# A change to a kernel

A Trainium2 kernel in Tile. Each change is traced through the code before it is run; then its result is given, and at the end why.

## The reference

~~~python
import jax, jax.numpy as jnp
from jax import lax
import numpy as np
D_MODEL = 1024
BATCH = 1
SEQ = 512
DEPTH = 1
HEAD_DIM = 64
N_FOX_HEADS = 8
N_SB_HEADS = 8
FOX_WIDTH = N_FOX_HEADS * HEAD_DIM
SB_WIDTH = N_SB_HEADS * HEAD_DIM
IN_COLS = 3 * FOX_WIDTH + N_FOX_HEADS + 3 * SB_WIDTH + 2 * D_MODEL
D_FF = 2816
CONV_WIDTH = 3
Q_BLOCK = 128
LN_EPS = 1e-5
N_MOD = 6
DEEPNORM_ALPHA = (2.0 * DEPTH) ** 0.25
DEEPNORM_BETA = (8.0 * DEPTH) ** -0.25
ATTN_SCALE = HEAD_DIM ** -0.5
kernel_name = "fox_stickbreak_gated_hybrid_deepnorm_adaln"
def _split_points():
    cols = [FOX_WIDTH] * 3 + [N_FOX_HEADS] + [SB_WIDTH] * 3 + [D_MODEL] * 2
    return [int(v) for v in np.cumsum(cols)[:-1]]
def _layer_norm(x, g, b):
    xf = x.astype(jnp.float32)
    mu = jnp.mean(xf, axis=-1, keepdims=True)
    var = jnp.mean(jnp.square(xf - mu), axis=-1, keepdims=True)
    y = (xf - mu) * lax.rsqrt(var + LN_EPS)
    return (y * g.astype(jnp.float32) + b.astype(jnp.float32)).astype(x.dtype)
def _to_heads(t, n_heads):
    b, s, _ = t.shape
    return t.reshape(b, s, n_heads, HEAD_DIM).transpose(0, 2, 1, 3)
def _merge_heads(t):
    b, h, s, d = t.shape
    return t.transpose(0, 2, 1, 3).reshape(b, s, h * d)
def _blocks(t):
    b, h, s = t.shape[:3]
    nb = s // Q_BLOCK
    t = t.reshape((b, h, nb, Q_BLOCK) + t.shape[3:])
    return jnp.moveaxis(t, 2, 0)
def _unblocks(t):
    nb, b, h, qb, d = t.shape
    return jnp.moveaxis(t, 0, 2).reshape(b, h, nb * qb, d)
def _forgetting_attention(q, k, v, log_f):
    s_len = q.shape[2]
    cum = jnp.cumsum(log_f, axis=-1)
    kpos = jnp.arange(s_len)
    def block(args):
        qi, cqi, bi = args
        qpos = bi * Q_BLOCK + jnp.arange(Q_BLOCK)
        logits = (jnp.einsum('bhqd,bhkd->bhqk', qi, k).astype(jnp.float32) * ATTN_SCALE
                  + cqi[..., None] - cum[:, :, None, :])
        causal = kpos[None, :] <= qpos[:, None]
        logits = jnp.where(causal, logits, -jnp.inf)
        p = jax.nn.softmax(logits, axis=-1)
        return jnp.einsum('bhqk,bhkd->bhqd', p.astype(v.dtype), v)
    nb = s_len // Q_BLOCK
    out = lax.map(block, (_blocks(q), _blocks(cum), jnp.arange(nb, dtype=jnp.int32)))
    return _unblocks(out)
def _stick_breaking_attention(q, k, v):
    s_len = q.shape[2]
    kpos = jnp.arange(s_len)
    def block(args):
        qi, bi = args
        qpos = bi * Q_BLOCK + jnp.arange(Q_BLOCK)
        z = jnp.einsum('bhqd,bhkd->bhqk', qi, k).astype(jnp.float32) * ATTN_SCALE
        strict = kpos[None, :] < qpos[:, None]
        log_beta = jax.nn.log_sigmoid(z)
        log_one_minus = jnp.where(strict, jax.nn.log_sigmoid(-z), 0.0)
        rest = lax.cumsum(log_one_minus, axis=3, reverse=True) - log_one_minus
        a = jnp.where(strict, jnp.exp(log_beta + rest), 0.0)
        return jnp.einsum('bhqk,bhkd->bhqd', a.astype(v.dtype), v)
    nb = s_len // Q_BLOCK
    out = lax.map(block, (_blocks(q), jnp.arange(nb, dtype=jnp.int32)))
    return _unblocks(out)
def _causal_depthwise_conv(h, w, b):
    s_len = h.shape[1]
    hp = jnp.pad(h, ((0, 0), (CONV_WIDTH - 1, 0), (0, 0)))
    out = b
    for tap in range(CONV_WIDTH):
        out = out + hp[:, tap:tap + s_len, :] * w[tap]
    return out
def setup_inputs(seed: int = 0) -> dict:
    key = jax.random.key(seed)
    ks = jax.random.split(key, 17)
    f32 = jnp.float32
    d = D_MODEL
    nrm = lambda k, shape, s: jax.random.normal(k, shape, f32) * s
    return {
        "x": nrm(ks[0], (BATCH, SEQ, d), 1.0),
        "c": nrm(ks[1], (BATCH, d), 1.0),
        "w_ada": nrm(ks[2], (d, N_MOD * d), 0.1 * d ** -0.5),
        "b_ada": nrm(ks[3], (N_MOD * d,), 0.01),
        "w_in": nrm(ks[4], (d, IN_COLS), d ** -0.5),
        "b_forget": jnp.linspace(1.0, 5.0, N_FOX_HEADS, dtype=f32) + nrm(ks[5], (N_FOX_HEADS,), 0.1),
        "w_fox_proj": nrm(ks[6], (FOX_WIDTH, d), FOX_WIDTH ** -0.5),
        "w_sb_proj": nrm(ks[7], (SB_WIDTH, d), SB_WIDTH ** -0.5),
        "w_o": nrm(ks[8], (d, d), DEEPNORM_BETA * d ** -0.5),
        "ln1_g": 1.0 + nrm(ks[9], (d,), 0.02),
        "ln1_b": nrm(ks[10], (d,), 0.02),
        "w_up": nrm(ks[11], (d, 2 * D_FF), d ** -0.5),
        "conv_w": nrm(ks[12], (CONV_WIDTH, 2 * D_FF), CONV_WIDTH ** -0.5),
        "conv_b": nrm(ks[13], (2 * D_FF,), 0.01),
        "w_down": nrm(ks[14], (D_FF, d), DEEPNORM_BETA * D_FF ** -0.5),
        "ln2_g": 1.0 + nrm(ks[15], (d,), 0.02),
        "ln2_b": nrm(ks[16], (d,), 0.02),
    }
def reference(x, c, w_ada, b_ada, w_in, b_forget, w_fox_proj, w_sb_proj, w_o,
              ln1_g, ln1_b, w_up, conv_w, conv_b, w_down, ln2_g, ln2_b):
    for _ in range(DEPTH):
        mod = c @ w_ada + b_ada
        sh1, sc1, gt1, sh2, sc2, gt2 = [m[:, None, :] for m in jnp.split(mod, N_MOD, axis=-1)]
        u = x * (1.0 + sc1) + sh1
        proj = u @ w_in
        q_a, k_a, v_a, f_a, q_b, k_b, v_b, g_a, g_b = jnp.split(proj, _split_points(), axis=-1)
        log_f = jax.nn.log_sigmoid((f_a + b_forget).astype(jnp.float32)).transpose(0, 2, 1)
        y_fox = _merge_heads(_forgetting_attention(
            _to_heads(q_a, N_FOX_HEADS), _to_heads(k_a, N_FOX_HEADS), _to_heads(v_a, N_FOX_HEADS), log_f))
        y_sb = _merge_heads(_stick_breaking_attention(
            _to_heads(q_b, N_SB_HEADS), _to_heads(k_b, N_SB_HEADS), _to_heads(v_b, N_SB_HEADS)))
        merged = jax.nn.sigmoid(g_a) * (y_fox @ w_fox_proj) + jax.nn.sigmoid(g_b) * (y_sb @ w_sb_proj)
        attn_out = merged @ w_o
        x = _layer_norm(DEEPNORM_ALPHA * x + (1.0 + gt1) * attn_out, ln1_g, ln1_b)
        u2 = x * (1.0 + sc2) + sh2
        h = _causal_depthwise_conv(u2 @ w_up, conv_w, conv_b)
        h_gate, h_val = jnp.split(h, 2, axis=-1)
        ffn_out = (jax.nn.silu(h_gate) * h_val) @ w_down
        x = _layer_norm(DEEPNORM_ALPHA * x + (1.0 + gt2) * ffn_out, ln2_g, ln2_b)
    return x
_drawn_inputs = setup_inputs
def setup_inputs(seed=0):
    import zlib
    import numpy as np
    out = dict(_drawn_inputs(seed))
    spreads = {}
    factors = {'b_ada': 6.635,
     'ln1_g': 2.728,
     'ln1_b': 2.798,
     'conv_b': 8.0,
     'ln2_g': 2.859,
     'ln2_b': 2.858}
    for name, (base, spread) in spreads.items():
        noise = np.random.default_rng([zlib.crc32(name.encode()), seed]).standard_normal(out[name].shape)
        drawn = base * np.exp(spread * noise) if base else spread * noise
        out[name] = __import__('jax').numpy.asarray(drawn.astype(out[name].dtype))
    for name, factor in factors.items():
        out[name] = (out[name] * factor).astype(out[name].dtype)
    return out
~~~

## The kernel

This version passes the check below. Parts that the changes do not touch are left out, as marked.

~~~python
from contextlib import ExitStack
import concourse.bass as bass
import concourse.tile as tile
from concourse import mybir
from concourse.masks import make_identity
from concourse._compat import with_exitstack
F32 = mybir.dt.float32
F32R = mybir.dt.float32r
BF16 = mybir.dt.bfloat16
AF = mybir.ActivationFunctionType
ALU = mybir.AluOpType
AX = mybir.AxisListType
PSUM = bass.MemoryType.PSUM
P = 128
T = 512
D = 1024
KT = D // P
NB = T // P
DFF = 2816
FT = DFF // P
FP = FT // 2
H = T // 2
# ... lines 23 to 27 left out
NG = 5
PAIRS = [(1, p) for p in range(4)] + [(0, p) for p in range(4)]
TILES = [(c, p) for p in range(1, 8) for c in "qk"]
TILES += [("sb", j) for j in range(NG, KT)] + [("fox", j) for j in range(KT)]
NZ = 58
LOADS = 5
# ... lines 34 to 40 stand in the diff
WARM = 14
CUT = 5
FILL = (15, 18, 18), (11, 11, 11)
@with_exitstack
def layer_kernel(ctx: ExitStack, tc: tile.TileContext, out, xT, x, cT, crow, wa0, wa1, bcol, bgt, w1, wct, wv, bf,
                 wp, wo, lncol, lnrow, wup, cwb, wdp):
    nc = tc.nc
    ctx.enter_context(tc.manual_schedule(engines={nc.sync.engine}))
# ... lines 49 to 58 stand in the diff
    def nm(s):
        cnt[0] += 1
        return f"{s}_{cnt[0]}"
    def bank():
        return pp.tile([P, 512], F32, name=nm("ps"), tag="ps")
    def paced(start, after):
        d = mybir.DependencyInfo(mybir.DependencyClass.Sync, mybir.DependencyReason.DATA)
        tc.add_manual_dep(start.ins, after.ins.name, d, reason="paced")
    def const(shape, dt, s):
        return cons.tile(shape, dt, name=s, tag=s)
    def fl(ap):
        return ap.bitcast(F32)
    def hi_of(o, i, scale=1.0):
# ... lines 72 to 78 stand in the diff
    cTs = const([P, KT], F32, "cTs")
    bcols = const([P, 4, KT], F32, "bcols")
    bcd = S.dma_start(bcols, bcol)
    warm = early.tile([P, 512], BF16, name="warm", tag="warm")
    V.memset(warm, 0.0)
    ident = const([P, P], F32, "ident")
    ones = const([P, P], F32, "ones")
    G.memset(ones, 1.0)
    sgt = const([P, 1], F32, "sgt")
    with tc.issue_after(bcd.ins):
        S.activation(sgt, ones[:, 0:1], AF.Sigmoid)
# ... lines 90 to 102 stand in the diff
    modc = const([P, 4, KT], F32, "modc")
    modr = const([P, 4, KT, 2], F32, "modr")
    def z(dt, s, shape=(P, 512)):
        return zp.tile(list(shape), dt, name=nm(s), tag="z", bufs=NZ)
    def mm3(ps, wh, wl, ah, al, first, last):
        PE.matmul(ps, wh, ah, start=first, stop=False)
        PE.matmul(ps, wh, al, start=False, stop=False)
        return PE.matmul(ps, wl, ah, start=False, stop=last)
    items = []
    state = {"load": 0, "proc": 0}
    def add_item(src, proc, cols=1024):
        items.append([src, proc, cols, None, None])
        return len(items) - 1
# ... lines 116 to 122 stand in the diff
                nc.sync.dma_start(it[3][:, c : c + w], src)
                c += w
            if len(it) > 5:
                G.dma_start(it[3], it[5], accum_op=ALU.add)
            state["load"] += 1
            while state["proc"] <= state["load"] - LOADS:
                process()
        while state["proc"] < min(len(items), i + 1 + ahead):
            process()
        return items[i][4]
    def process():
        it = items[state["proc"]]
        if state["proc"] < EARLY:
            with tc.issue_after(state["k" if state["proc"] else "after"].ins):
                it[4] = it[1](it[3])
        else:
            it[4] = it[1](it[3])
        state["proc"] += 1
    def split_proc(r, cols=1024):
        h = stg.tile([P, 1024], F32R, name=nm("wh"), tag="wh", bufs=WBUFS)
        l = stg.tile([P, 1024], F32R, name=nm("wl"), tag="wl", bufs=WBUFS)
        state["hi"] = S.activation(h[:, 0:cols], r[:, 0:cols], AF.Copy)
# ... lines 145 to 147 left out
    grp = [bank() for _ in range(8)]
    pend = {}
    fpad = early.tile([P, KT, P], F32R, name="fpad", tag="fpad")
    G.memset(fl(fpad), 0.0)
    PE.matmul(grp[0], ones[0:1, :], cbr, start=True, stop=True)
    S.activation(cbc[:, 512:1024], grp[0], AF.Copy)
    for n in range(WARM):
        PE.matmul(grp[5], warm[:, 0:P], warm, start=True, stop=True)
    def mod_sum(w, col, wt, c, e):
        o = modr[:, w, col, e : e + 1]
        return V.scalar_tensor_tensor(wt[:, c], wt[:, c], 1.0, cbc[:, c], ALU.mult, ALU.mult, accum_out=o)
    def mod_col(w, col, wt):
        mod_sum(w, col, wt, slice(0, D), 0)
        b, o = bcols[:, w, col : col + 1], modc[:, w, col : col + 1]
        return V.tensor_tensor(o, modr[:, w, col, 0:1], b, ALU.add)
    def first_load(j):
        wa = [early.tile([P, D], F32, name=nm("wa"), tag="wa", bufs=5) for _ in range(2)]
        r = stg.tile([P, 1024], F32, name=nm("raw"), tag="raw", bufs=LOADS)
# ... lines 166 to 183 left out
    def first_acc(j):
        wa = pend[j][0]
        if j == 0:
# ... lines 187 to 192 left out
            for q in range(2):
                raw = modr[:, q, j, :]
                state["modc"] = V.scalar_tensor_tensor(modc[:, q, j : j + 1], raw[:, 0:1], raw[:, 1:2], bcols[:, q, j : j + 1], ALU.add, ALU.add)
        else:
            mod_col(0, j, wa[0])
            state["modc"] = mod_col(1, j, wa[1])
    def first_split(j):
        r = pend[j][2]
        h = stg.tile([P, 1024], F32R, name=nm("wh"), tag="wh", bufs=WBUFS)
        l = stg.tile([P, 1024], F32R, name=nm("wl"), tag="wl", bufs=WBUFS)
# ... lines 203 to 213 left out
    def first_mod(j):
# ... lines 215 to 217 left out
        u = state["u"] = S.activation(a, xt, AF.Identity, bias=sh, scale=sc)
        if j:
            h, l, r = pend[j][2:]
            with tc.issue_after(state["modc"].ins):
                state["after"] = lo_of(l[:, 0:W1C], r[:, 0:W1C], h[:, 0:W1C])
            with tc.issue_after(u.ins):
                u = state["u"] = S.activation(xt, xt, AF.Identity, bias=sh, scale=sc)
            with tc.issue_after(state["after"].ins):
                state["after"] = lo_of(b, xt, a)
        else:
            h, l, r = pend[j][2:]
            ts = V.tensor_scalar(xt, xt, sc, sh, ALU.mult, ALU.add)
            with tc.issue_after(ts.ins):
                ts = lo_of(l[:, 0:384], r[:, 0:384], h[:, 0:384])
            with tc.issue_after(ts.ins):
                state["after"] = lo_of(b, xt, a)
        with tc.issue_after(u.ins), tc.issue_after(state["after"].ins):
            first_pad(j)
        uh.append(a)
        ul.append(b)
# ... lines 238 to 244 left out
    def first_mm(j, gs):
        ops = [(g, n, m) for g in gs for n, m in enumerate(first_ops(j, g))]
        if j < KT - 1:
            ops.sort(key=lambda o: o[1] + 3 * (o[0] == 7))
        for g, n, (w, u) in ops:
# ... lines 250 to 255 left out
    for j in range(KT):
        if j + 2 < KT:
            first_load(j + 2)
        if j + 1 < KT:
            with tc.issue_after(state["u"].ins):
                first_split(j + 1)
            with tc.issue_after(state["after"].ins):
# ... lines 263 to 271 left out
    st0.close()
    st2 = ExitStack()
    att = st2.enter_context(tc.tile_pool(name="att", bufs=1, reuse_waits="tile"))
# ... lines 275 to 277 left out
    for e in ptc:
        for t in e:
            G.memset(fl(t[:, 0:128]), 0.0)
    s2t = [att.tile([68, 512], F32R, name=f"s2_{i}", tag=f"s2_{i}") for i in range(4)]
    m2t = [att.tile([68, 512], F32R, name=f"m2_{i}", tag=f"m2_{i}") for i in range(4)]
    for t in s2t:
        G.memset(fl(t[64:68, :]), 1.0)
        G.memset(fl(t[64:66, :]), -1.0)
    for t in m2t:
        G.memset(fl(t[64:68, :]), 0.0)
    chi = att.tile([NH, 2, 512], F32R, name="chi", tag="chi")
    fq = [z(F32, "fq", (NH, 512)) for i in range(2)]
    def forget_evac():
        S.activation(fq[0], grp[7][64 : 64 + NH, :], AF.Copy)
# ... lines 292 to 305 left out
    gated = []
# ... lines 307 to 318 left out
    def idx(br, h):
# ... lines 320 to 366 left out
    def vgroup(br, q, n):
        if q == 0:
            vbk[br] = [bank() for _ in range(NB)]
        ps = vbk[br]
# ... lines 371 to 374 left out
        for k, j in kj:
# ... lines 376 to 380 left out
            if k == KT - 1:
                for half in range(2):
                    v_evac(br, j, half, ps[j])
            yield 3
    def proj(n, after):
        ps = bank()
        h, l = weights(n)
# ... lines 388 to 392 left out
    def stage_a(br, h):
        d = hd[(br, h)]
        bk = [bank(), bank(), bank()]
# ... lines 396 to 401 left out
        def mask(i):
            b, o = OFS[i]
            if br == 0:
                PE.matmul(bk[b][:, o + i * P : o + i * P + P], identb, mska, start=False, stop=True)
# ... lines 406 to 414 left out
        if br == 0:
            sm = att.tile([P, 12], F32, name=nm("sm"), tag="sm", bufs=3)
            for i in (0, 2, 1, 3):
                b, o = OFS[i]
                c = slice(o, o + (i + 1) * P)
                V.tensor_reduce(sm[:, i : i + 1], bk[b][:, c], AX.X, ALU.max, negate=True)
                S.activation(pt[b][:, c], bk[b][:, c], AF.Exp, bias=sm[:, i : i + 1], accum_out=sm[:, 4 + i : 5 + i])
# ... lines 422 to 426 left out
        else:
            for b in (0, 2, 1):
                w = SEG[b][-1][1]
                om = z(F32, "om")
                S.activation(om[:, 0:w], bk[b][:, 0:w], AF.Sigmoid, scale=-1.0)
                d["last"] = S.activation(pt[b][:, 0:w], bk[b][:, 0:w], AF.Sigmoid)
                G.memset(pt[b][:, SEG[b][0][1] - 1 : w : 384], 0.0)
                for s, e in SEG[b]:
                    d0 = om[:, s + 1 : e][:, ::-1]
                    V.tensor_tensor_scan(d0, d0, dg[:, 513 - (e - s) : 512][:, ::-1], 0.0, ALU.mult, ALU.max)
                    G.tensor_tensor(pt[b][:, s : e - 1], pt[b][:, s : e - 1], om[:, s + 1 : e], ALU.mult)
        d["pt"] = pt
        scored.add(idx(br, h))
        if br == 0 and h + 4 < NH:
            decay_rows(h + 4)
        if br == 1 and h >= 4 and gated:
            decay_rows(h - 4)
    TRL = (((0, 0), (0, 1), (0, 2), (0, 3)), ((1, 1), (1, 2), (1, 3)), ((3, 3), (2, 2), (2, 3)))
    def stage_b(br, h):
# ... lines 446 to 449 left out
        for e, lst in enumerate(TRL):
            bk = bank()
            w = len(lst) * P
            for q, (j, i) in enumerate(lst):
# ... lines 454 to 461 left out
            d["ph"].append(ph)
            d["pl"].append(pl)
    AVL = ((0, 0, 0, 0, 512), (1, 1, 0, 128, 384), (2, 2, 256, 256, 256), (3, 2, 0, 256, 256))
    yf, yh, yl = {}, {}, {}
    def stage_c(br, h):
        d = hd.pop((br, h))
        ps = bank()
        for a, src in enumerate((d["ph"], d["pl"])):
            for j, e, so, to, w in AVL:
                PE.matmul(ps[:, to : to + w], v_part(br, h, j), src[e][:, so : so + w], start=a == 0 and j == 0, stop=a == 1 and j == 3)
# ... lines 472 to 476 left out
        S.activation(tmp[a, :], ps[b, :], AF.Copy)
        V.tensor_tensor(yf[p][a, :], ps[a, :], tmp[a, :], ALU.add)
# ... lines 479 to 482 left out
    def gt_tile(i):
        t = cons.tile([P, D], F32, name=f"gt{i}", tag="gt")
        nc.sync.dma_start(t, bgt[i : i + 1, :].broadcast_to([P, D]))
        return t
    gt = [None, None]
    ada_st = {}
    def ada_proc(n):
        def f(r):
            if 8 <= n < 24:
                mod_col(2 + (n - 8) // 8, n % 8, r)
                return
            g, q = n // 4, n % 4
            if q == 0:
                ada_st[g] = z(F32, "ac2")
                V.tensor_scalar_mul(ada_st[g], r[:, 0:512], cTs[:, 0:1])
            acc = ada_st[g]
            for e in range(2):
                k = 2 * q + e
                if k > 0:
                    V.scalar_tensor_tensor(acc, r[:, e * 512 : (e + 1) * 512], cTs[:, k : k + 1], acc, ALU.mult, ALU.add)
        return f
    def ada_split(g, n):
        weights(n, 0)
        acc = ada_st[g]
        ah, al = z(F32R, "ach"), z(F32R, "acl")
        hi_of(ah, acc)
        lo_of(al, acc, ah)
        ada_st[g] = ah, al
        yield 0
    def ada_sum(g):
        ah, al = ada_st.pop(g)
        ps = bank()
        i = 0 if g < 2 else 1
        if gt[i] is None:
            gt[i] = gt_tile(i)
        PE.matmul(ps, onesr, ah, start=True, stop=False)
        PE.matmul(ps, onesr, al, start=False, stop=True)
        t = gt[i][:, (g % 2) * 512 : (g % 2 + 1) * 512]
        V.scalar_tensor_tensor(t, ps, 1.0, t, ALU.add, ALU.add)
        yield 4
    sg, ma, wps = {}, {}, {}
    def gate_after(br, j):
        def f(ps):
            sg[(br, j)] = z(F32, "sg")
            S.activation(sg[(br, j)], ps, AF.Sigmoid)
        return f
    def bproj(br, j, n, after):
        ps = bank()
        h, l = weights(n)
# ... lines 532 to 536 left out
        V.tensor_tensor(m, ps, m, ALU.mult)
        after(m)
    woh, wol = [], []
    def wo_proc(r):
        G.tensor_tensor(r, r, gt[0], ALU.mult)
        h = [z(F32R, "woh") for _ in range(2)]
        l = [z(F32R, "wol") for _ in range(2)]
        for e in range(2):
            c = slice(e * 512, (e + 1) * 512)
            hi_of(h[e], r[:, c])
# ... lines 547 to 557 stand in the diff
        for e in range(2):
            c = slice(e * 512, (e + 1) * 512)
            state["last"] = S.activation(h[e], r[:, c], AF.Copy)
            lo_of(l[e], r[:, c], h[e])
        return h, l
    def split_cols(cols):
        def f(r):
            return split_proc(r, cols)
        return f
# ... lines 567 to 569 left out
    def add_ada(n=1):
        for _ in range(n):
            if skip[0]:
                skip[0] -= 1
            elif adas[0] < 32:
                add_item(wa1[adas[0]], ada_proc(adas[0]))
                adas[0] += 1
                if adas[0] in (4, 8):
                    stream.append((ada_split, (adas[0] // 4 - 1, len(items) - 1)))
                    sums.append([len(stream) + 3, adas[0] // 4 - 1])
    marks = {}
    seq = PAIRS
    def add_proj(n, after):
        stream.append((proj, (add_item(wct[TILES.index(n)], split_proc), after)))
        flush_sum(len(stream))
    def flush_sum(n):
        if sums and n >= sums[0][0]:
            stream.append((ada_sum, (sums.pop(0)[1],)))
    wpi = {}
    def add_bproj(br, j, after):
        if j % 2 == 0:
            wpi[br] = add_item(wp[br, j // 2], split_proc)
        stream.append((bproj, (br, j, wpi[br], after)))
    def add_pair(p):
        br, pr = seq[p]
        for c, ev in (("q", q_evac), ("k", k_evac)):
            if (c, p) in TILES:
                add_proj((c, p), lambda ps, ev=ev: ev(br, pr, ps))
                marks[(p, c)] = len(stream)
                add_ada(p > 1)
    def add_values(br, ada):
        for j in range(4):
            late = br == 0 and j == 2
            n = add_item(wv[br, j], v_proc if late else split_proc)
            if late:
                vfi.append(n)
            stream.append((vgroup, (br, j, n)))
            add_ada(ada)
    def add_gate(br, j):
        add_proj(("sb" if br == 1 else "fox", j), gate_after(br, j))
        add_ada()
    gb = list(range(NG, KT))
# ... lines 612 to 621 left out
    add_gate(1, gb.pop(0))
    add_pair(5)
    marks["y1"] = len(stream)
    bj = list(range(KT))
    for p, nb in (6, 3), (7, 5):
        add_pair(p)
# ... lines 628 to 634 stand in the diff
            G.tensor_tensor(m, m, ma[j], ALU.add)
            a, b = z(F32R, "mh"), z(F32R, "ml")
            hi_of(a, m)
            lo_of(b, m, a)
            mh.append(a)
            ml.append(b)
        return f
    wos = [0]
    def add_wo():
        if wos[0] < KT:
            add_item(wo[wos[0]], wo_proc)
            wos[0] += 1
    for j in range(3):
        add_gate(0, j)
    marks["y0"] = len(stream)
# ... lines 650 to 655 stand in the diff
            add_gate(0, j + 3)
    skip[0] = 0
    add_ada(32 - adas[0])
    while wos[0] < KT:
        add_wo()
    last_wo = len(items) - 1
# ... lines 662 to 675 left out
    def fill_to(mark):
        while cur["n"] < mark:
# ... lines 678 to 694 left out
    for n, (b, h) in enumerate(heads):
# ... lines 696 to 710 left out
            fill(9)
        stage_c(b, h)
        if n == 7:
            lim[0] = marks["y0"]
        if n == 15:
# ... lines 716 to 722 stand in the diff
    u2l = u2p.tile([P, KT, 512], F32R, name="u2l", tag="u2l")
    lnc = const([P, 2, KT], F32, "lnc")
    nc.sync.dma_start(lnc, lncol)
    gm = const([P, KT], F32, "gm")
    bm = const([P, KT], F32, "bm")
    V.scalar_tensor_tensor(gm, lnc[:, 0, :], -0.5, modc[:, 3, :], ALU.mult, ALU.mult)
    V.tensor_tensor(bm, lnc[:, 1, :], modc[:, 3, :], ALU.mult)
    V.tensor_tensor(bm, bm, modc[:, 2, :], ALU.add)
    epsc = const([P, 1], F32, "epsc")
    G.memset(epsc, EPS)
    def ln_stats(st):
        mv = cons.tile([P, 8], F32, name=nm("mv"), tag="mv", bufs=2)
        V.bn_aggr(mv[:, 0:2], st)
        v, s, y, t = mv[:, 2:3], mv[:, 3:4], mv[:, 4:5], mv[:, 5:6]
        S.activation(s, mv[:, 1:2], AF.Sqrt, bias=epsc)
        V.tensor_scalar_add(v, mv[:, 1:2], EPS)
        V.reciprocal(y, s)
        V.scalar_tensor_tensor(t, y, y, v, ALU.mult, ALU.mult)
        V.scalar_tensor_tensor(y, t, -3.0, y, ALU.add, ALU.mult)
        return mv[:, 0:1], y
    def ln_row(n):
        t = [z(F32, "lnr") for _ in range(2)]
        for e in range(2):
            nc.sync.dma_start(t[e], lnrow[n : n + 1, e * 512 : (e + 1) * 512].broadcast_to([P, 512]))
        if n % 2 == 0:
            for e in range(2):
                S.activation(t[e], t[e], AF.Copy, scale=-0.5 * ALPHA)
        else:
            for e in range(2):
                S.activation(t[e], t[e], AF.Copy, scale=ALPHA)
        return t
    cw = const([P, 2 * FT, 4], F32, "cw")
    nc.sync.dma_start(cw, cwb)
    x1 = []
    lnr = []
    o_st = {}
    def o_mm(i, ks):
        tb = slice(i * P, (i + 1) * P)
        if i not in o_st:
            xn = [z(F32, "xn") for _ in range(2)]
            for e in range(2):
                nc.sync.dma_start(xn[e], x[tb, e * 512 : (e + 1) * 512])
            o_st[i] = xn, [bank(), bank()]
# ... lines 766 to 771 left out
    def o_norm(i):
        xn, ps2 = o_st.pop(i)
        st = cons.tile([P, 2, 6], F32, name=nm("st"), tag="st", bufs=2)
        for e in range(2):
            ps = ps2[e]
            V.scalar_tensor_tensor(xn[e], xn[e], ALPHA, ps, ALU.mult, ALU.add)
            V.bn_stats(st[:, e, :], xn[e])
        mu, rs = ln_stats(st)
        for e in range(2):
            V.tensor_scalar(xn[e], xn[e], mu, rs, ALU.subtract, ALU.mult)
        x1.append(xn)
    def o_turn(i):
        tb = slice(i * P, (i + 1) * P)
        xn = x1[i]
        pts = [bank(), bank()]
# ... lines 787 to 790 left out
        for q in range(4):
            c = slice(q * P, (q + 1) * P)
            S.activation(ufs[0][:, c], pts[0][:, c], AF.Identity, bias=bm[:, q : q + 1], scale=gm[:, q : q + 1])
            V.tensor_scalar(ufs[1][:, c], pts[1][:, c], gm[:, q + 4 : q + 5], bm[:, q + 4 : q + 5], ALU.mult, ALU.add)
# ... lines 795 to 798 left out
    def o_x1(i, e):
        if not lnr:
            lnr.extend([ln_row(0), ln_row(1)])
        V.tensor_tensor(x1[i][e], x1[i][e], lnr[0][e], ALU.mult)
        V.tensor_tensor(x1[i][e], x1[i][e], lnr[1][e], ALU.add)
    def raw_proc(r):
        return r
    def halves_proc(r):
        h, l = z(F32R, "wdh"), z(F32R, "wdl")
        hi_of(h, r[:, 0:512])
        lo_of(l, r[:, 0:512], h)
        return h, l
# ... lines 811 to 828 stand in the diff
        wui.append(add_item(wup[n], split_proc))
        if n >= 5 and n % 4 == 1 and n < 2 * FT - 2:
# ... lines 831 to 861 stand in the diff
            if ks[-1] == KT - 1:
                o_norm(i)
    for i in range(2, NB):
        o_mm(i, range(KT))
        o_norm(i)
        for t in ((0, 1), (2,))[i - 2]:
            o_turn(t)
    weights(wui[0], 0)
    bks = [bank() for n in range(NSPLIT)]
    for n in range(NSPLIT):
        wt = weights(wui[n], 1 if n + 1 < NSPLIT else 0)
# ... lines 873 to 875 left out
    hs, ops, s4s = [], [], []
    lo, hi = slice(0, H), slice(H, T)
    top = [slice(i * P, (i + 1) * P) for i in range(2)]
    bot = [slice(H + i * P, H + (i + 1) * P) for i in range(2)]
# ... lines 880 to 884 left out
    def ready(p):
        ops[p][2] = [halves(ops[p][2][:, c]) for c in (lo, hi)]
    def blocks(e, o):
        g = z(F32, "sg1")
        if len(ops) % 2 == 0:
            s4s.append(z(F32, "sg4"))
        s4 = s4s[-1][:, lo if len(ops) % 2 == 0 else hi]
        ops.append([e, o, g, s4])
        V.tensor_tensor(g[:, lo], e[:, hi], e[:, lo], ALU.subtract)
        V.tensor_tensor(g[:, hi], o[:, lo], e[:, lo], ALU.subtract)
        V.tensor_tensor(e[:, lo], g[:, hi], e[:, hi], ALU.add)
        V.tensor_tensor(s4, o[:, hi], e[:, lo], ALU.subtract)
# ... lines 897 to 901 left out
        ops[-1] += [fh, fo]
        yield
        ops[-1][0:2] = [halves(e[:, hi]), halves(o[:, hi])]
        if len(ops) <= GS:
            ready(len(ops) - 1)
        if len(ops) <= SS:
            ops[-1][3] = halves(s4)
        yield
    def product(ps, ah, al, bh, bl, first, last):
        PE.matmul(ps, ah, bh, start=first, stop=False)
        PE.matmul(ps, ah, bl, start=False, stop=False)
        return PE.matmul(ps, al, bh, start=False, stop=last)
    yz = []
    def early_products(p):
        if p == 0:
            yz.extend([[bank() for _ in range(2)] for _ in range(3)])
        h, l = weights(pi[p][2])
        b11 = items[pi[p][1]][4]
        fh, fo = ops[p].pop(4), ops[p].pop(4)
        e = ops[p][0]
        ends = p == 0, p == FP - 1
        for i in range(2):
            product(yz[2][i], e[:, top[i]], e[:, bot[i]], *b11, *ends)
        for a, rows in enumerate((top, bot)):
            for i in range(2):
# ... lines 927 to 933 stand in the diff
            ps = bks[n]
            up_mm(ps, h, l, slice(256, 512))
        else:
            ps = bank()
            h, l = weights(wui[n], min(LOADS - 1, wui[min(n + 2, 2 * FT - 1)] - wui[n]))
            up_mm(ps, h, l, slice(0, 512))
            if n % 2 == 0 and 6 <= n < 22:
# ... lines 941 to 950 stand in the diff
        V.scalar_tensor_tensor(t[:, 1:], ps[:, 0:511], cw[:, n, 1:2], t[:, 1:], ALU.mult, ALU.add)
        V.scalar_tensor_tensor(t[:, 2:], ps[:, 0:510], cw[:, n, 0:1], t[:, 2:], ALU.mult, ALU.add)
        if n > 3:
            next(work, None)
        if n % 2 == 1:
            g, v = hc
            hc = []
            S.activation(g, g, AF.Silu)
            V.tensor_tensor(g, g, v, ALU.mult)
            hs.append(g)
            if n % 4 == 3:
                work = blocks(*hs)
                hs = []
                if n < 2 * FT - 1:
                    next(work)
# ... lines 966 to 972 stand in the diff
        return [t[:, e * 512 : (e + 1) * 512] for t in w]
# ... lines 974 to 980 stand in the diff
        tb = slice(i * P, (i + 1) * P)
        mu, rs = ln_stats(st[:, 0 : len(pieces), :])
        for e, c0, c1 in pieces:
            c = slice(e * 512 + c0, e * 512 + c1)
            v = r[i][e][:, c0:c1]
            V.scalar_tensor_tensor(v, v, mu, lnr[0][:, c], ALU.subtract, ALU.mult)
        for e, c0, c1 in pieces:
            c = slice(e * 512 + c0, e * 512 + c1)
            v = r[i][e][:, c0:c1]
# ... lines 990 to 1024 stand in the diff
            for i in range(2):
                V.tensor_tensor(q1[i], q1[i], Z[i], ALU.add)
# ... lines 1027 to 1084 stand in the diff
    c = np.ascontiguousarray
    w_in, w_ada = a["w_in"], a["w_ada"]
    wk = w_ada.reshape(KT, P, 6, D)
    r = {}
    r["xT"] = c(a["x"][0].T)
    r["x"] = a["x"][0]
    r["cT"] = c(a["c"][0].reshape(KT, P).T)
    r["crow"] = a["c"]
    wt = c(w_ada.T).reshape(6, KT, P, D)
    r["wa0"] = c(wt[0:2].transpose(1, 0, 2, 3))
    kf = wk[:, :, [2, 5]].reshape(4, 2, P, 2, 2, 512).transpose(3, 4, 0, 2, 1, 5).reshape(2, 8, P, D)
# ... lines 1096 to 1098 left out
    r["bgt"] = c(a["b_ada"].reshape(6, D)[[2, 5]])
# ... lines 1100 to 1108 left out
    r["wv"] = c(wv.reshape(2, 4, 2, P, 512).transpose(0, 1, 3, 2, 4).reshape(2, 4, P, D))
    starts = [col(*t) for t in TILES]
    r["wct"] = c(np.stack([w_in[:, s : s + P].reshape(KT, P, P).transpose(1, 0, 2).reshape(P, D) for s in starts]))
    r["bf"] = c(a["b_forget"].reshape(NH, 1))
    wpj = np.stack([a["w_fox_proj"], a["w_sb_proj"]]).reshape(2, 4, P, 4, 2, P)
    r["wp"] = c(wpj.transpose(0, 3, 2, 4, 1, 5).reshape(2, 4, P, D))
    r["wo"] = c(a["w_o"].reshape(KT, P, D))
    r["lncol"] = c(np.stack([a["ln1_g"].reshape(KT, P), a["ln1_b"].reshape(KT, P)]).transpose(2, 0, 1))
    r["lnrow"] = c(np.stack([a["ln1_g"], a["ln1_b"], a["ln2_g"], a["ln2_b"]]))
    wu = a["w_up"].reshape(KT, P, 2, FT, P)
    r["wup"] = c(wu.transpose(3, 2, 1, 0, 4).reshape(2 * FT, P, D))
    cwb = np.concatenate([a["conv_w"], a["conv_b"][None]], axis=0).reshape(4, 2, FT, P)
    r["cwb"] = c(cwb.transpose(3, 2, 1, 0).reshape(P, 2 * FT, 4))
    wd = a["w_down"].reshape(FP, 2, P, 2, 512)
    b11, b12, b21, b22 = [wd[:, m, :, n] for m in range(2) for n in range(2)]
    r["wdp"] = c(np.concatenate([b11, b12, b22, b21], axis=2))
    return r
_NAMES = ["xT", "x", "cT", "crow", "wa0", "wa1", "bcol", "bgt", "w1", "wct", "wv", "bf", "wp", "wo", "lncol", "lnrow",
          "wup", "cwb", "wdp"]
def kernel(**inputs):
# ... lines 1129 to 1134 left out
    for n in _NAMES:
        v = packed[n]
        arrays[f"in_{n}"] = v
        args.append(nc.dram_tensor(f"in_{n}", v.shape, mybir.dt.from_np(v.dtype), kind="ExternalInput").ap())
    o = nc.dram_tensor("out_0", (T, D), F32, kind="ExternalOutput").ap()
# ... lines 1140 to 1142 left out
    return r.results[0]["out_0"].reshape(1, T, D)
~~~

## The check

Each version is built for the chip and then run in the instruction-level simulator with its race detector on. The run must end, and the outputs must be finite and agree with the reference within bounds. A version can fail by a data race, a semaphore race, a deadlock, NaN or inf, wrong values, a read of memory that it has not written, or a refusal by the build. The simulator fills memory that was never written with NaN and refuses most reads of bytes that still belong to an earlier tile. Tile gives a tile its slot at its first write; tiles of one tag take their slots in the order in which the code first writes them, while other ready work may be reordered; a deadlock over slots is found when the kernel is built.

## Change 1, to the kernel above

~~~diff
--- before.py
+++ after.py
@@ -34,7 +34,7 @@
 WBUFS = 3
 AHEAD = 2
 NSPLIT = 3
-LATE = 6
+LATE = 8
 EARLY = 2
 GS = 9
 SS = 10
@@ -49,10 +49,12 @@
     V, S, G, PE = nc.vector, nc.scalar, nc.gpsimd, nc.tensor
     cons = ctx.enter_context(tc.tile_pool(name="cons", bufs=1))
     t13 = [tc.dram_tile([P, 1024], F32, name=f"t13_{p}") for p in range(FP)]
-    wgt = [tc.dram_tile([P, 512], F32, name=f"wgt_{q}") for q in range(LATE)]
+    wgt = [tc.dram_tile([P, 512], F32, name=f"wgt_{q}") for q in range(FP)]
+    st1 = ExitStack()
     stg = ctx.enter_context(tc.tile_pool(name="stg", bufs=1))
     pp = ctx.enter_context(tc.tile_pool(name="pp", bufs=8, space=PSUM))
     zp = ctx.enter_context(tc.tile_pool(name="zp", bufs=1))
+    pre = st1.enter_context(tc.tile_pool(name="pre", bufs=1))
     st0 = ExitStack()
     early = st0.enter_context(tc.tile_pool(name="early", bufs=1))
     cnt = [0]
@@ -72,7 +74,9 @@
         S.activation(o, i, AF.Copy, scale=scale)
     def lo_of(o, i, hi):
         return V.tensor_tensor(o, i, fl(hi), ALU.subtract)
-    cbc = const([P, D], F32, "cbc")
+    def preset(shape, dt, s):
+        return pre.tile(shape, dt, name=s, tag=s)
+    cbc = preset([P, D], F32, "cbc")
     cbr = early.tile([1, 512], F32, name="cbr", tag="cbr")
     nc.sync.dma_start(cbr, crow[:, 512:1024])
     S.dma_start(cbc[:, 0:512], crow[:, 0:512].broadcast_to([P, 512]))
@@ -90,13 +94,13 @@
     make_identity(nc, ident)
     onesr = const([P, P], F32R, "onesr")
     V.tensor_copy(onesr, ones)
-    identb = const([P, P], BF16, "identb")
+    identb = preset([P, P], BF16, "identb")
     V.tensor_copy(identb, ident)
-    zerob = const([P, P], BF16, "zerob")
+    zerob = preset([P, P], BF16, "zerob")
     G.memset(zerob, 0.0)
-    mska = const([P, P], BF16, "mska")
+    mska = preset([P, P], BF16, "mska")
     G.affine_select(mska, zerob, pattern=[[-1, P]], compare_op=ALU.is_ge, fill=NEG, base=0, channel_multiplier=1)
-    dg = const([P, 512], F32, "dg")
+    dg = preset([P, 512], F32, "dg")
     G.memset(dg[:, 0:384], 0.0)
     G.tensor_copy(dg[:, 384:512], ident)
     bfs = const([NH, 1], F32, "bfs")
@@ -116,7 +120,10 @@
     def weights(i, ahead=AHEAD):
         while state["load"] < min(len(items), i + LOADS):
             it = items[state["load"]]
-            it[3] = stg.tile([P, 1024], F32, name=nm("raw"), tag="raw", bufs=LOADS)
+            if it[2] == 512:
+                it[3] = state["late"].tile([P, 512], F32, name=nm("rl"), tag="rl", bufs=4)
+            else:
+                it[3] = stg.tile([P, 1024], F32, name=nm("raw"), tag="raw", bufs=LOADS)
             c = 0
             for src in it[0] if isinstance(it[0], list) else [it[0]]:
                 w = src.shape[-1]
@@ -547,11 +554,6 @@
             lo_of(l[e], r[:, c], h[e])
         woh.append(h)
         wol.append(l)
-    def scale_proc(q):
-        def f(r):
-            V.tensor_tensor(r[:, 0:512], r[:, 0:512], gt[1][:, 512:1024], ALU.mult)
-            G.dma_start(wgt[q], r[:, 0:512])
-        return f
     def wdc_proc(r):
         h = [z(F32R, "wdh") for _ in range(2)]
         l = [z(F32R, "wdl") for _ in range(2)]
@@ -628,7 +630,8 @@
         for _ in range(nb):
             j = bj.pop(0)
             add_bproj(1, j, lambda m, j=j: ma.__setitem__(j, m))
-            add_ada()
+            if j >= 3:
+                add_ada()
     mh, ml = [], []
     def merge(j):
         def f(m):
@@ -650,6 +653,7 @@
     flush_sum(1 << 30)
     for j in range(KT):
         add_bproj(0, j, merge(j))
+        add_ada()
         if j < 5:
             add_wo()
         if j + 3 < KT:
@@ -716,7 +720,10 @@
             lim[0] = len(stream)
         fill(f3)
     fill(1 << 30)
+    weights(last_wo, 0)
     st2.close()
+    st1.close()
+    lnp = ctx.enter_context(tc.tile_pool(name="lnp", bufs=1))
     st3 = ExitStack()
     u2p = st3.enter_context(tc.tile_pool(name="u2p", bufs=1, reuse_waits="tile"))
     u2h = u2p.tile([P, KT, 512], F32R, name="u2h", tag="u2h")
@@ -811,18 +818,21 @@
     def pair_proc(p):
         def f(r):
             b = items[pi[p][0]][4]
+            g = z(F32, "wg")
+            V.tensor_tensor(g, r[:, 0:512], gt[1][:, 512:1024], ALU.mult)
             V.tensor_tensor(r[:, 0:512], r[:, 0:512], b[:, 0:512], ALU.add)
             V.tensor_tensor(r[:, 512:1024], r[:, 512:1024], r[:, 0:512], ALU.add)
             w = wdc_proc(r)
             with tc.issue_after(state["last"].ins):
                 S.dma_start(t13[p], b)
+                S.dma_start(wgt[p], g)
             return w
         return f
     wui, pi = [], []
     def add_pair_items(p):
         pi.append([add_item(wdp[p][:, 0:1024], raw_proc)])
         items[-1].append(wdp[p][:, 512:1536])
-        pi[p].append(add_item(wdp[p][:, 0:512], halves_proc, 512))
+        pi[p].append(add_item(wdp[p][:, 0:512], halves_proc))
     def add_pair_sums(p):
         pi[p].append(add_item(wdp[p][:, 1024:2048], pair_proc(p)))
     for n in range(2 * FT):
@@ -831,31 +841,33 @@
             add_pair_items((n - 5) // 4)
         if n >= 6 and n % 4 == 2:
             add_pair_sums((n - 6) // 4)
-        if 0 <= n - 2 * FT + LATE + 2 < LATE:
-            q = n - 2 * FT + LATE + 2
-            add_item(wdp[FP - LATE + q][:, 1024:1536], scale_proc(q), 512)
-    zi, vi, cli, ci = [], [], [], []
+    zi, vi, xi, cli, wi = [], [], [], [], []
     def add_late():
         if len(cli) < LATE:
-            q = len(cli)
-            cli.append(add_item([wgt[q], wdp[FP - LATE + q][:, 1536:2048]], wdc_proc))
-    for n, half in (zi, 512), (vi, 0):
-        for p in range(0, FP, 2):
-            ws = [t13[q][:, half : half + 512] for q in range(p, min(p + 2, FP))]
-            n.append(add_item(ws, split_cols(512 * len(ws)), 512 * len(ws)))
-            if half and p == 2:
-                add_pair_items(FP - 1)
-                add_pair_sums(FP - 1)
-            if not half or p == 8:
-                add_late()
-    for p in range(FP - LATE):
-        ci.append(add_item(wdp[p][:, 1024:2048], split_proc))
+            cli.append(add_item(wgt[FP - LATE + len(cli)], halves_proc, 512))
+    def add_two(n, src, p, end):
+        ws = [src(q) for q in range(p, min(p + 2, end))]
+        n.append(add_item(ws, split_cols(512 * len(ws))))
+    for p in range(0, FP, 2):
+        add_two(zi, lambda q: t13[q][:, 512:1024], p, FP)
+        if p == 0:
+            add_pair_items(FP - 1)
+            add_pair_sums(FP - 1)
+    for p in range(0, FP, 2):
+        add_two(vi, lambda q: t13[q][:, 0:512], p, FP)
+        if p > 2:
+            add_late()
+    for p in range(0, FP, 2):
+        add_two(xi, lambda q: wdp[q][:, 1536:2048], p, FP)
+        if p < 8:
+            add_late()
+    for p in range(0, FP - LATE, 2):
+        add_two(wi, lambda q: wgt[q], p, FP - LATE)
     def up_mm(ps, h, l, ts):
         for k in range(KT):
             c = slice(k * P, (k + 1) * P)
             m = mm3(ps[:, ts], h[:, c], l[:, c], u2h[:, k, ts], u2l[:, k, ts], k == 0, k == KT - 1)
         return m
-    weights(last_wo, 0)
     for ks in (range(CUT), range(CUT, KT)):
         for i in range(2):
             o_mm(i, ks)
@@ -927,7 +939,7 @@
                 m = product(yz[a][i], fh[:, rows[i]], fo[:, rows[i]], h[a], l[a], *ends)
         ops[p][0] = None
         return m
-    hc = []
+    hc, lnr2 = [], []
     for n in range(2 * FT):
         if n < NSPLIT:
             h, l = items[wui[n]][4]
@@ -941,10 +953,18 @@
                 o_x1((n - 6) // 4, n // 2 % 2 == 0)
             if n >= 7 and n % 4 == 3:
                 early_products((n - 7) // 4)
-            if n in (3, 4):
-                list(ada_split(n + 3, 0))
-            if n in (4, 5):
-                list(ada_sum(n + 2))
+            if n == 3:
+                for g in (6, 7):
+                    list(ada_split(g, 0))
+            if n == 4:
+                for g in (6, 7):
+                    list(ada_sum(g))
+        if n == 24:
+            for i in range(2):
+                lnr2.append(lnp.tile([P, D], F32, name=f"ln2_{i}", tag=f"ln2_{i}"))
+                nc.sync.dma_start(lnr2[i], lnrow[2 + i : 3 + i, :].broadcast_to([P, D]))
+        if n == 28:
+            S.activation(lnr2[0], lnr2[0], AF.Copy, scale=-0.5)
         t = z(F32, "cv")
         hc.append(t)
         S.activation(t, ps, AF.Identity, bias=cw[:, n, 3:4], scale=cw[:, n, 2:3])
@@ -966,7 +986,8 @@
     st3.close()
     fin = ctx.enter_context(tc.tile_pool(name="fin", bufs=1, reuse_waits="tile"))
     def fine(s):
-        return fin.tile([P, 512], F32, name=nm(s), tag="fz", bufs=12)
+        return fin.tile([P, 512], F32, name=nm(s), tag="fz", bufs=10)
+    state["late"] = fin
     r = x1
     g0, g1 = gt[1][:, 0:512], gt[1][:, 512:1024]
     def half(w, e):
@@ -974,7 +995,6 @@
     def gated(i, e, t, src, op=ALU.add):
         V.tensor_tensor(t, src, (g0, g1)[e], ALU.mult)
         V.tensor_tensor(r[i][e], r[i][e], t, op)
-    wc = {}
     def stat_tile():
         return cons.tile([P, 3, 6], F32, name=nm("st"), tag="st3", bufs=2)
     def tail(i, st, pieces, eng):
@@ -990,35 +1010,37 @@
             V.scalar_tensor_tensor(v, v, rs, lnr[1][:, c], ALU.mult, ALU.add)
             eng.dma_start(out[tb, c], v)
     p1, u2, q1, u3, c22 = [[fine(n) for _ in range(2)] for n in ("p1", "u2", "q1", "u3", "c22")]
-    def t_phase(ps, idx, half, mark):
+    def phase(ps, idx, end, take, mark):
         for n, k in enumerate(idx):
             w = weights(k)
-            for p in range(2 * n, 2 * n + 2):
-                if half == 0 and GS <= p < FP:
-                    ready(p)
-            for a in range(2):
-                p = 2 * n + a
-                if p < FP:
-                    t = ops[p][2][half]
-                    for i in range(2):
-                        m = product(ps[i], t[:, top[i]], t[:, bot[i]], *([v[:, a * 512 : (a + 1) * 512] for v in w]), p == 0, p == FP - 1)
-                    ops[p][2][half] = None
-            mark(n, m)
-    def z_mark(n, m):
+            for a, p in enumerate(range(2 * n, min(end, 2 * n + 2))):
+                t = take(p)
+                for i in range(2):
+                    product(ps[i], t[:, top[i]], t[:, bot[i]], *half(w, a), p == 0, p == FP - 1)
+            mark(n)
+    def g_part(c):
+        def f(p):
+            t = ops[p][2][c]
+            ops[p][2][c] = None
+            return t
+        return f
+    def z_mark(n):
         if n < 2:
             next(work)
             next(work, None)
         if n == 2:
             early_products(FP - 1)
+        if n == 3:
             Y, Z2, P1 = yz
             for i in range(2):
                 S.activation(p1[i], P1[i], AF.Copy)
             for i in range(2):
                 V.tensor_tensor(u2[i], p1[i], Y[i], ALU.subtract)
                 V.tensor_tensor(q1[i], u2[i], Z2[i], ALU.add)
-        if n in (3, 4):
-            gated(n - 1, 0, p1[n - 3], p1[n - 3])
-    def v_mark(n, m):
+        if n < 5:
+            for p in range(max(GS, 2 * n + 2), min(FP, 2 * n + 4)):
+                ready(p)
+    def v_mark(n):
         for p in range(max(SS, 2 * n), min(FP, 2 * n + 2)):
             ops[p][3] = halves(ops[p][3])
         if n == 0:
@@ -1027,58 +1049,58 @@
                 V.tensor_tensor(u3[i], u2[i], Z[i], ALU.add)
         if n in (1, 2):
             gated(n - 1, 0, q1[n - 1], q1[n - 1])
-        if n == 2:
-            for i in range(2):
-                t = fin.tile([P, D], F32, name=f"ln2_{i}", tag=f"ln2_{i}")
-                paced(G.dma_start(t, lnrow[2 + i : 3 + i, :].broadcast_to([P, D])), m)
-                lnr.append(t)
-        if n == 5:
-            S.activation(lnr[0], lnr[0], AF.Copy, scale=-0.5)
-    lnr = []
-    Z = [bank() for _ in range(2)]
-    t_phase(Z, zi, 0, z_mark)
-    W = [bank() for _ in range(2)]
-    t_phase(W, vi, 1, v_mark)
-    for i in range(2):
-        V.tensor_tensor(c22[i], u3[i], W[i], ALU.add)
-        V.tensor_tensor(u2[i], u2[i], W[i], ALU.add)
-    for i in range(2):
-        gated(i, 1, c22[i], c22[i], ALU.subtract)
-    X, W = [[bank() for _ in range(2)] for _ in range(2)]
     def first_rows(i):
         st = stat_tile()
         for e in range(2):
             V.bn_stats(st[:, e, :], r[i][e])
         tail(i, st, [(0, 0, 512), (1, 0, 512)], G)
-    for p in range(FP - LATE):
-        o, sp = ops[p][1], ops[p][3]
-        w = weights(ci[p])
-        for i in range(2):
-            product(X[i], o[:, top[i]], o[:, bot[i]], *half(w, 1), p == 0, False)
-        for i in range(2):
-            product(W[i], sp[:, top[i]], sp[:, bot[i]], *half(w, 0), p == 0, p == FP - LATE - 1)
-        if p % 2 == 0 and p < 4:
-            first_rows(p // 2)
-    for q in range(LATE):
-        wc[q] = weights(cli[q])
+    def x_mark(n):
+        if n == 0:
+            for i in range(2):
+                V.tensor_tensor(c22[i], u3[i], W1[i], ALU.add)
+                V.tensor_tensor(u2[i], u2[i], W1[i], ALU.add)
+        if n in (1, 2):
+            gated(n - 1, 1, c22[n - 1], c22[n - 1], ALU.subtract)
+        if n in (3, 4):
+            first_rows(n - 3)
+        if n == 4:
+            for i in range(2):
+                gated(2 + i, 1, u2[i], u2[i], ALU.subtract)
+    lnr = lnr2
+    Z = [bank() for _ in range(2)]
+    phase(Z, zi, FP, g_part(0), z_mark)
+    W1 = [bank() for _ in range(2)]
+    phase(W1, vi, FP, g_part(1), v_mark)
+    X = [bank() for _ in range(2)]
+    phase(X, xi, FP, lambda p: ops[p][1], x_mark)
+    W = [bank() for _ in range(2)]
+    sts = [cons.tile([P, 3, 6], F32, name=nm("st"), tag="st4", bufs=2) for _ in range(2)]
+    def w_mark(n):
+        if n == 0:
+            for i in range(2):
+                V.tensor_tensor(p1[i], p1[i], X[i], ALU.add)
+                gated(2 + i, 0, p1[i], p1[i])
+                V.bn_stats(sts[i][:, 0, :], r[2 + i][0])
+    for n, k in enumerate(wi):
+        w = weights(k)
+        for a, p in enumerate(range(2 * n, min(FP - LATE, 2 * n + 2))):
+            t = ops[p][3]
+            for i in range(2):
+                product(W[i], t[:, top[i]], t[:, bot[i]], *half(w, a), p == 0, i == 1 and p == FP - LATE - 1)
+        w_mark(n)
+    wc = [weights(k) for k in cli]
+    V.tensor_tensor(r[3][1], r[3][1], W[1], ALU.add)
     for i in range(2):
-        V.tensor_tensor(u2[i], W[i], u2[i], ALU.subtract)
-        gated(2 + i, 1, u2[i], u2[i])
-    for i in range(2):
-        st = stat_tile()
-        pieces = [(0, 0, 512), (1, 0, 512)] if i == 0 else [(0, 0, 512), (1, 0, 256), (1, 256, 512)]
+        pieces = [(1, 0, 512)] if i == 0 else [(1, 0, 256), (1, 256, 512)]
         for n, (e, c0, c1) in enumerate(pieces):
-            ps = bank()[:, 0 : c1 - c0] if e else X[i]
+            ps = bank()[:, 0 : c1 - c0] if i else W[0]
             for q in range(LATE):
-                t = ops[FP - LATE + q][3 if e else 1]
-                product(ps, t[:, top[i]], t[:, bot[i]], wc[q][0][1 - e][:, c0:c1], wc[q][1][1 - e][:, c0:c1], e == 1 and q == 0, q == LATE - 1)
+                t = ops[FP - LATE + q][3]
+                product(ps, t[:, top[i]], t[:, bot[i]], wc[q][0][:, c0:c1], wc[q][1][:, c0:c1], i == 1 and q == 0, q == LATE - 1)
             v = r[2 + i][e][:, c0:c1]
-            if e:
-                V.tensor_tensor(v, v, ps, ALU.add)
-            else:
-                gated(2 + i, 0, p1[i], ps)
-            V.bn_stats(st[:, n, :], v)
-        tail(2 + i, st, pieces, nc.sync)
+            V.tensor_tensor(v, v, ps, ALU.add)
+            V.bn_stats(sts[i][:, n + 1, :], v)
+        tail(2 + i, sts[i], [(0, 0, 512)] + pieces, nc.sync)
 def _pack(inputs):
     import numpy as np
     a = {k: np.ascontiguousarray(v) for k, v in inputs.items()}
~~~

### Trace

1. Hunks in order.
 - `LATE` goes 6→8, so `FP - LATE` = 3.
 - `wgt` becomes 11 DRAM tiles. Pool `pre` (stack `st1`) now holds `cbc`, `identb`, `zerob`, `mska`, `dg`.
 - `weights` sends items with `it[2] == 512` to tag "rl" (4 slots) in `state["late"]`.
 - `scale_proc` is removed. Ada items are shifted in the stream.
 - `weights(last_wo, 0)` moves before `st2.close()`; `st1` closes there and pool `lnp` opens.
 - `pair_proc` makes a z tile "wg" and stores it to `wgt[p]`.
 - The late item list is rebuilt (`zi, vi, xi, cli, wi`).
 - Ada groups 6 and 7 finish at n=3 and 4. `lnr2` loads at n=24.
 - "fz" has 10 slots. The tail phases are rewritten, with PSUM tiles `Z`, `W1`, `X`, `W`.

2. Pool nesting. `pre` opens after `zp`, `early` opens and closes above it, then `att` opens and closes, then `st1.close()`. After that come `lnp`, `u2p` and, once `st3` closes, `fin`. This is last-in first-out throughout.

3. Does anything read `cbc` after `pre` closes? `mod_col` runs from `ada_proc` for 8 ≤ n < 24. All ada items precede the last `add_wo`, and `weights(last_wo, 0)` processes every item up to it before `st1.close()`. The masks and `dg` are read in `stage_a`, finished by `fill(1 << 30)` and the head loop. The transposes in `o_turn` are left out; no printed line there reads a `pre` tile.

4. Space in the `u2p` phase, in bytes per partition.
 - `zp`: 58×2048 = 118784. `stg`: 20480+12288+12288 = 45056. `u2p`: 32768. `lnp`: 8192. Sum 204800.
 - Printed `cons`, padded to 32 bytes: `gt` 4096; `ident`, `ones`, `onesr` 1536; `cw` 704; `modr` 256; `modc` and `bcols` 256; `lnc` 64; six small tiles (`cTs`, `sgt`, `bfs`, `gm`, `bm`, `epsc`) 192; "mv" 64; "st" 128; "st3" 192; "st4" 192. Sum 7680.
 - Total 212480 against 224−16 = 208 KiB = 212992. The Trainium skill gives that figure as approximate, so a few hundred bytes remain. Unseen constants could eat them, but no printed line shows one.
 - In the `fin` phase, 20480+8192 replaces the 32768 of `u2p`, so it is smaller. The attention phase grows only by the 192 bytes of "st4".

5. Is `gt[1]` set before `pair_proc(0)` reads it? The items run wup4, wup5, a0, b0, wup6, s0, wup7. At n=4, `ahead` = min(4, 4) reaches wup6. At n=5 the distance is 5, capped to 4, and reaches s0. `ada_sum(6)` and `ada_sum(7)` run in n=4, so `gt[1]` has both halves written in program order. Its slot, shared by tag "gt", was last read as `gt[0]` in `wo_proc`, already emitted.

6. z slots at the up-phase peak, when s9 is processed (n=41). Pairs 0–8 hold 4 each (o, two g halves, s4) = 36; pair 9 holds 6; `x1` 8; b9 2; the cv tile of n=40 1. That is 53; "wg" makes 54 and `wdc_proc` four more, 58 of 58. The next cv waits for one release: "wg" goes with `S.dma_start(wgt[p], g)`, which follows the `h[1]` activation and needs no later slot. No cycle.

7. z slots for pair 10. After zi0, pairs 0–8 hold 36−2 = 34, pair 9 holds 3, pair 10 six, `x1` 8, b10 2: 53. "wg" and four more again give 58. A hidden extra tile would only wait for zi1's matmuls, which free g halves and use tags "wh" and "wl".

8. DRAM order for `t13[10]`. Indices: zi0=0, a10=1, b10=2, s10=3, zi1=4 … zi5=8. In `weights(zi1)`, after load 7 the counter is 8, so `state["proc"] <= 3` processes s10, and only then is zi5, the reader of `t13[10]`, emitted. `wgt[10]` is read by cli7, far later. Load 6 may need the raw slot of a10, released by s10's work; s10's own load 3 precedes it on the sync queue, so nothing circles.

9. Tag "rl". `state["late"] = fin` is set after the up loop, whose last loads reach only s10. cli0 follows vi2. Within five items at most three are cli, so four slots suffice. `add_two` leaves `cols` at 1024, so the single-block items use raw.

10. PSUM banks. `yz` holds 6 and `Z` 2, eight in all; the last conv banks are read by then. `yz` is evacuated in `z_mark(3)`, before `W1`. `X`, `W` and the two final banks fit after `Z` and `W1` are read. Each vector operation there has one PSUM input.

11. Readiness. `z_mark(3)` gives p in range(9, 10) and `z_mark(4)` range(10, 11); their first uses are at n=4 and n=5. `v_mark(5)` makes the s4 halves of pair 10. `work` is advanced four times, before `early_products(10)` at n=2.

12. Arithmetic.
 - Rows 2–3, left: before, g0·p1 and g0·X were added apart; now `p1 += X` and one `gated`.
 - Right: before, g1·(W − u2) for the unscaled part plus scaled late products; now every W weight is b22·g1 from `wgt`, and `gated(2 + i, 1, u2[i], u2[i], ALU.subtract)` removes g1·u2. `r[:, 0:512]` is b22 when `g` is formed, before the in-place sum.
 - `W[0]` starts at p=0 and stops at q=7. `W[1]` stops at p=2 and is added to `r[3][1]`; the two 256-column banks start afresh at q=0.
 - `sts` slot 0 is filled in `w_mark(0)`, slots 1 and 2 later, matching the `pieces` given to `tail`. `lnr2[0]` is scaled by −0.5 at n=28, after its load at n=24.
 - `fine` makes exactly ten tiles.

13. The ada shift. `add_ada` calls before `flush_sum(1 << 30)` fall by three; with twelve from pairs and several from gates, count 8 is reached unless the unseen `skip` is large. The sums for `gt[0]` then precede the wo items.

14. Weighing. No printed line yields a fault. The riskiest new access is the read of `gt[1]` in `pair_proc`, closed by `ada_sum` at n=4 against processing at n=5. The remaining risks are the few hundred bytes of step 4 and the full z tag, closed by the release in step 6. The forecast is that the version will pass.

Verdict before the run: it passes the check (chance of passing: 76 in 100).

### Result

The version passed the check. It also gave the right result on a Trainium2 chip.

## Why change 1 passed

A near version produced NaN or inf:

~~~text
NonfiniteError: t13_10_72 has 65536 nan elements, 100%
~~~

From that version to this one:

~~~diff
--- before.py
+++ after.py
@@ -121,5 +121,8 @@
         while state["load"] < min(len(items), i + LOADS):
             it = items[state["load"]]
-            it[3] = stg.tile([P, 1024], F32, name=nm("raw"), tag="raw", bufs=LOADS)
+            if it[2] == 512:
+                it[3] = state["late"].tile([P, 512], F32, name=nm("rl"), tag="rl", bufs=4)
+            else:
+                it[3] = stg.tile([P, 1024], F32, name=nm("raw"), tag="raw", bufs=LOADS)
             c = 0
             for src in it[0] if isinstance(it[0], list) else [it[0]]:
@@ -628,4 +631,6 @@
             j = bj.pop(0)
             add_bproj(1, j, lambda m, j=j: ma.__setitem__(j, m))
+            if j >= 3:
+                add_ada()
     mh, ml = [], []
     def merge(j):
@@ -828,5 +833,5 @@
         pi.append([add_item(wdp[p][:, 0:1024], raw_proc)])
         items[-1].append(wdp[p][:, 512:1536])
-        pi[p].append(add_item(wdp[p][:, 0:512], halves_proc, 512))
+        pi[p].append(add_item(wdp[p][:, 0:512], halves_proc))
     def add_pair_sums(p):
         pi[p].append(add_item(wdp[p][:, 1024:2048], pair_proc(p)))
@@ -843,8 +848,8 @@
     def add_two(n, src, p, end):
         ws = [src(q) for q in range(p, min(p + 2, end))]
-        n.append(add_item(ws, split_cols(512 * len(ws)), 512 * len(ws)))
+        n.append(add_item(ws, split_cols(512 * len(ws))))
     for p in range(0, FP, 2):
         add_two(zi, lambda q: t13[q][:, 512:1024], p, FP)
-        if p == 2:
+        if p == 0:
             add_pair_items(FP - 1)
             add_pair_sums(FP - 1)
@@ -949,8 +954,10 @@
             if n >= 7 and n % 4 == 3:
                 early_products((n - 7) // 4)
-            if n in (3, 4):
-                list(ada_split(n + 3, 0))
-            if n in (4, 5):
-                list(ada_sum(n + 2))
+            if n == 3:
+                for g in (6, 7):
+                    list(ada_split(g, 0))
+            if n == 4:
+                for g in (6, 7):
+                    list(ada_sum(g))
         if n == 24:
             for i in range(2):
@@ -980,5 +987,6 @@
     fin = ctx.enter_context(tc.tile_pool(name="fin", bufs=1, reuse_waits="tile"))
     def fine(s):
-        return fin.tile([P, 512], F32, name=nm(s), tag="fz", bufs=12)
+        return fin.tile([P, 512], F32, name=nm(s), tag="fz", bufs=10)
+    state["late"] = fin
     r = x1
     g0, g1 = gt[1][:, 0:512], gt[1][:, 512:1024]
@@ -1023,4 +1031,5 @@
         if n == 2:
             early_products(FP - 1)
+        if n == 3:
             Y, Z2, P1 = yz
             for i in range(2):
~~~

The fragile place is the read of `t13[10]` by the last zi item. The loader emits that read when it loads the item, while the store `S.dma_start(t13[p], b)` is emitted only when `pair_proc(10)` is processed.

In this version `if p == 0:` gives zi0=0, a10=1, b10=2, s10=3, zi1=4 … zi5=8. Before load 8 the counter is 8, and `while state["proc"] <= state["load"] - LOADS` processes everything up to item 3, s10. The write comes first, with no place to spare: s10 lies exactly five items before zi5.

The near version had `if p == 2:`, so s10=4 and zi5=8 still. After `weights(zi1)`, items 0 to 3 are processed; `weights(zi2)` then loads 6, 7 and 8, and the limit is still 3 when 8 is loaded. zi5's load precedes the store. The 65536 NaN elements are 128×512, the single-tile half that zi5 reads; the message names the tile, and the count makes zi5 the reader, since the vi item that reads the other half is loaded after s10 is processed.

The rule is in the code: the loop `while state["proc"] <= state["load"] - LOADS` surely processes an item before a load only if it lies five or more places ahead. The kernel before the change also used `p == 2`, but its `add_late()` at `p == 8` put one item before zi5, making it 9.

The trace in hindsight. Step 8 decided it: its indices and the limit of 3 recount correctly, and the near run shows the failure one place later. Step 14 ranks the `gt[1]` read as riskiest; that read is safe as step 5 says, but the order in step 8, which has no place to spare, was the more fragile one.

Steps 6 and 7 rest on the left-out `halves`, step 13 on the unseen `skip`, and step 4 on constants not printed. The pass settles that the space fits, that the full z tag does not deadlock, and that the ada sums arrive in time.

To carry over. When items in a prefetch queue are reordered and one item's processing stores DRAM that a later item loads, count the places between them: here the producer must lie at least `LOADS` items before the reader, unless an earlier `weights` call has already processed it, and removing a filler item breaks that distance as surely as moving the producer.
